# A change to a kernel

A Trainium2 kernel in Tile. Each change is traced through the code before it is run; then its result is given, and at the end why.

## The inputs

From the reference program:

~~~python
D_MODEL = 1024
BATCH = 1
SEQ = 512
DEPTH = 2
GRID_W = 64
CTX_LEN = 256
N_MIXERS = 2
N_CONV_LAYERS = (DEPTH + 1) // 2
N_ATTN_LAYERS = DEPTH // 2
CONV_WIDTH = 31
HEAD_DIM = 64
N_HEADS = D_MODEL // HEAD_DIM
N_KV_HEADS = N_HEADS // 4
GQA_GROUP = N_HEADS // N_KV_HEADS
QKV_DIM = (N_HEADS + 2 * N_KV_HEADS) * HEAD_DIM
WINDOW = 128
BLOCK = 128
ROPE_BASE = 10000.0
D_FF = 2816
FFN_CONV_WIDTH = 3
EPS = 1e-6
NEG = -1e30
DEPTH_2 = 1
MIX_WIDTH = D_MODEL
ATTN_HEADS = 6
ATTN_KV_HEADS = 2
ATTN_GROUP = ATTN_HEADS // ATTN_KV_HEADS
ATTN_WIDTH = ATTN_HEADS * HEAD_DIM
ATTN_KV_WIDTH = ATTN_KV_HEADS * HEAD_DIM
BLOCK_Q = 128
N_BUCKETS = 32
MAX_EXACT = N_BUCKETS // 2
MAX_DISTANCE = WINDOW
RWKV_HEADS = 6
RWKV_HEAD_DIM = 64
RWKV_WIDTH = RWKV_HEADS * RWKV_HEAD_DIM
D_DECAY_LORA = 32
D_AAA_LORA = 32
D_MV_LORA = 16
D_GATE_LORA = 64
RWKV_SHIFT_COLS = 3 * RWKV_WIDTH + D_DECAY_LORA + D_AAA_LORA + D_GATE_LORA
MEM_TOKENS = 256
MEM_HEADS = 4
CONV_WIDTH_2 = 3
def setup_inputs(seed=0):
    out = dict(first_inputs(seed))
    for name, value in second_inputs(seed + 1).items():
        if name != "x":
            out[name + "_2"] = value
    return out
def setup_inputs(seed=0):
    import zlib
    import numpy as np
    out = dict(_drawn_inputs(seed))
    spreads = {}
    factors = {'norm1_g': 3.09,
     'conv_b_pw1': 8.0,
     'conv_b_dw': 4.605,
     'conv_ln_g': 2.749,
     'conv_ln_b': 7.936,
     'conv_b_pw2': 4.519,
     'attn_sink': 64.0,
     'ffn_b_dw': 4.151,
     'attn_q_norm_2': 5.678,
     'attn_k_norm_2': 5.225,
     'attn_sinks_2': 41.488,
     'rwkv_w2_2': 8.394,
     'rwkv_k_k_2': 26.946,
     'rwkv_ln_b_2': 33.91,
     'mem_norm_g_2': 6.989,
     'mem_q_norm_2': 8.0,
     'mem_k_norm_2': 8.0,
     'conv_b_2': 11.91,
     'rel_bias_2': 4.381,
     'rwkv_a2_2': 3.026,
     'rwkv_k_a_2': 4.545,
     'rwkv_ln_w_2': 6.387,
     'ffn_norm_g_2': 2.743}
    for name, (base, spread) in spreads.items():
        noise = np.random.default_rng([zlib.crc32(name.encode()), seed]).standard_normal(out[name].shape)
        drawn = base * np.exp(spread * noise) if base else spread * noise
        out[name] = jnp.asarray(drawn.astype(out[name].dtype))
    for name, factor in factors.items():
        out[name] = (out[name] * factor).astype(out[name].dtype)
    return out
~~~

## The kernel

This version passes the check below. Parts that the changes do not touch are left out, as marked.

~~~python
import math
from contextlib import ExitStack, contextmanager
import numpy as np
import concourse.bass as bass
import concourse.tile as tile
from concourse import mybir
F32 = mybir.dt.float32
F32R = mybir.dt.float32r
AF = mybir.ActivationFunctionType
ALU = mybir.AluOpType
AX = mybir.AxisListType
PSUM = bass.MemoryType.PSUM
D = 1024
KT = D // 128
SEQ = 512
# ... lines 16 to 18 left out
FT = DFF // 128
EPS = 1e-6
GN_EPS = 64e-5
L2_EPS = 1e-12
# ... lines 23 to 40 left out
def build(tc, ins, out, stop=None, dbg=None):
# ... lines 42 to 44 left out
def _build(ctx, tc, ins, out, stop, dbg):
    nc = tc.nc
    pe, act, dve, pool, sp = nc.tensor, nc.scalar, nc.vector, nc.gpsimd, nc.sync
    def mkpool(name, bufs=1, **kw):
# ... lines 49 to 54 left out
    cur.bufs, cur.tags, cur.done, cur.st = {}, {}, [0] * KT, None
# ... lines 56 to 72 left out
    def ps(cols=512, tag="mm", parts=128):
        n = cur.turn.get(tag, 0)
        cur.turn[tag] = n + 1
        p, bufs = cur.tags[tag][n % len(cur.tags[tag])]
        return p.tile([parts, cols], F32, tag=tag, bufs=bufs, name=tag)
    def wk(cols, tag, bufs=1, dt=F32, parts=128, first=False):
        p, bufs = cur.sm, cur.bufs.get(tag, bufs)
        if cur.st and tag in ("cv", "u"):
            n = cur.turn.get(tag, 0)
            cur.turn[tag] = n + 1
            p, bufs = (cur.st, 2) if first or n % bufs < 2 else (p, bufs - 2)
        return p.tile([parts, cols], dt, tag=tag, bufs=bufs, name=tag)
    def early(k):
        return tc.high_priority(offset=max(0, tc.cur_priority - cur.done[k]))
    vec = cst.tile([128, NV], F32, name="vec")
    sp.dma_start(out=vec, in_=ins["vecs"])
    ident = cst.tile([128, 128], F32, name="ident")
    sp.dma_start(out=ident, in_=ins["ident"])
    ones = cst.tile([128, 2], F32, name="ones")
# ... lines 92 to 94 left out
    def V(name, i=0, n=1):
        o, c = _VOFF[name]
        assert i + n <= c
        return vec[:, o + i : o + i + n]
    cur.nw, cur.early_w = 0, False
    def load_unit(src, u, cols=2048):
        raw = cur.wp.tile([128, 2048], F32, tag="raw", bufs=cur.raw, name="raw")
        sp.dma_start(out=raw[:, :cols], in_=src[u][:, :cols])
        return raw
    def split_w(raw, h, p=None):
        part = raw[:, h * 1024 : (h + 1) * 1024]
# ... lines 106 to 109 left out
        hi = p.tile([128, 1024], F32R, tag="wh", bufs=n, name="wh")
        lo = p.tile([128, 1024], F32R, tag="wl", bufs=n, name="wl")
# ... lines 112 to 116 left out
        raw = cur.wa.tile([128, 1024], F32, tag="raw", bufs=1, name="raw")
        sp.dma_start(out=raw, in_=wup[0][:, 0:1024])
        return split_w(raw, 0, cur.wa)
    def mm3(pieces, w, xs, first, last, mcol, kept=lambda x: x):
        whi, wlo = w
        xhi, xlo = xs
        c = slice(mcol, mcol + 128)
        for p, s in pieces:
            kept(pe.matmul(p, whi[:, c], xhi[:, s], start=first, stop=False))
        for p, s in pieces:
            kept(pe.matmul(p, whi[:, c], xlo[:, s], start=False, stop=False))
        for p, s in pieces:
            kept(pe.matmul(p, wlo[:, c], xhi[:, s], start=False, stop=last))
# ... lines 130 to 132 left out
    def stats_R(tiles, T, pre=None):
        nt = T // 128
        S = None
        for k, row in enumerate(tiles):
# ... lines 137 to 148 left out
        pc = ps(nt, tag="aux")
# ... lines 150 to 152 left out
    def rstd_from(pc, nt, scale=1.0 / D, eps=eps_t):
        r = (cur.st or cur.sm).tile([128, 8], F32, tag="rs", bufs=4, name="rs")
        act.activation(out=r[:, :nt], in_=pc, func=AF.Sqrt, scale=scale, bias=eps)
        dve.reciprocal(out=r[:, :nt], in_=r[:, :nt])
# ... lines 157 to 160 left out
            pb = ps(n * 128, tag="aux")
# ... lines 162 to 164 left out
    def rms_R(tiles, T, R=None):
        pc, nt = stats_R(tiles, T)
# ... lines 167 to 173 left out
    def ffn(first, h, X, R, wup, wdn, fw, fb, T, shifted, g2, finish=None, CH=2, hook=None):
# ... lines 175 to 229 left out
                raw = cur.wp.tile([128, 2048], F32, tag="raw", bufs=cur.raw, name="raw")
# ... lines 231 to 238 left out
        def down(fs):
# ... lines 240 to 245 left out
            for m in range(KT):
# ... lines 247 to 251 left out
                for i, (p, _) in enumerate(pieces):
                    hs = h[m][i]
# ... lines 254 to 279 left out
    hl = [hlp.tile([128, SEQ], F32, name=f"hl{k}") for k in range(KT)]
# ... lines 281 to 288 left out
    def new_X(T=TOK + 2):
# ... lines 290 to 292 left out
    mod = [cst.tile([128, 48, 2], F32, name=f"mod{i}") for i in range(2)]
    def load_ada(cb, kp):
        t = cur.sm.tile([128, 2, 512], F32, tag="ra", bufs=2, name="ra")
        sp.dma_start(out=t, in_=ins["ada1"][cb, kp])
        return t
    def ada_pe(u, scp):
        g, k = divmod(u, KT)
        if k == 0:
            cur.ada = ps(512, tag="aux")
        p = cur.ada
        t = load_unit(ins["ada0"], u)
        for q in range(4):
            pe.matmul(p[32 * q : 32 * q + 32], scp[:, k], t[:, q * 512 : (q + 1) * 512], start=k == 0, stop=k == KT - 1, tile_position=(0, 32 * q))
        if k < KT - 1:
            return
        row = wk(512, "arow", 1)
        act.copy(out=row, in_=p)
        pc = ps(512, tag="aux")
        for f in range(4):
            pe.transpose(pc[:, f * 128 : (f + 1) * 128], row[:, f * 128 : (f + 1) * 128], ident)
        dve.tensor_tensor(
            out=mod[0][:, g * 16 : g * 16 + 16, :].rearrange("p (q f) t -> p q f t", q=4),
            in0=pc.rearrange("p (f q t) -> p q f t", f=4, q=4)[:, :, :, 0:2],
            in1=V("ada_b0", g * 16, 16).rearrange("p (q f) -> p q f", q=4).unsqueeze(3).to_broadcast([128, 4, 4, 2]), op=ALU.add)
    def ada_dve(i, units):
        for cb in range(12):
            both = cb < 4
            acc = [wk(512, f"ac{q}") for q in range(2 if both else 1)]
            for kp in range(4):
                t = load_ada(cb, kp)
                for q in range(2):
                    k = 2 * kp + q
                    for n, a in enumerate(acc):
                        if k == 0:
                            dve.tensor_scalar(out=a, in0=t[:, q, :], scalar1=sc2[:, k, n : n + 1], scalar2=None, op0=ALU.mult)
                        else:
# ... lines 329 to 339 stand in the diff
        for q in range(n):
            dve.scalar_tensor_tensor(out=t[:, :, q], in0=mod[i][:, chunk * 8 : chunk * 8 + 8, q], scalar=1.0, in1=V(g, 0, 8), op0=ALU.add, op1=ALU.mult)
        return t
    def shift_cols(X, i, chunk, n=2):
        for k in range(KT):
            s = mod[i][:, chunk * 8 + k, :] if n == 2 else mod[i][:, chunk * 8 + k, 0:1].to_broadcast([128, 2])
            act.activation(out=X[k][0][:, 0:2], in_=s, func=AF.Copy)
            dve.tensor_tensor(out=X[k][1][:, 0:2], in0=s, in1=X[k][0][:, 0:2], op=ALU.subtract)
    VW = 832
    C0 = SEQ + 30
    SW = C0 + CTX + 16
    AW = C0 + CTX
    FILL = (0, 2, 2, 2, 2, 1, 1, 1, 1)
    NPE = (4, 4, 4, 4, 4, 4, 4, 5)
    ORD = (8, 'x', 9, 10, 'q', 11)
    LAT, CT = slice(0, SEQ), slice(SEQ, TOK)
    cur.raw, cur.w = 3, 3
    psa = ctx.enter_context(ExitStack())
    psa.enter_context(banks("ab_p2", ss=1))
    psa.enter_context(banks("ab_p0", mm=5))
    psa.enter_context(banks("ab_p1", aux=2))
    with sub("a_x", "xp"), sub("a_w", "wp"), sub("a_s", "sm"):
# ... lines 362 to 372 left out
        S = None
        for k in range(KT):
# ... lines 375 to 377 left out
            if S is None:
                S = q
            else:
                S2 = wk(AW, "accp", 2)[:, 0:TOK]
                dve.tensor_tensor(out=S2, in0=S, in1=q, op=ALU.add)
                S = S2
        pc = ps(6)
# ... lines 385 to 388 left out
        dve.reciprocal(out=r[:, :6], in_=r[:, :6])
        for i0, n in ((0, 4), (4, 2)):
            pb = ps(n * 128)
# ... lines 392 to 400 left out
        w0 = {h: split_w(raw0, h) for h in (1, 0)}
        X = new_X(TOK)
# ... lines 403 to 409 left out
        def pw2_weights(ms):
            ws = []
# ... lines 412 to 421 left out
        shifts, parts = {}, {}
        dwt = wk(512, "dwt")
        sp.dma_start(out=dwt, in_=ins["dwt"])
# ... lines 425 to 501 left out
                p = ps(a.stop - a.start, tag="aux")
# ... lines 503 to 552 left out
        last = diagonals(KT - 1)
# ... lines 554 to 566 left out
        X = new_X(TOK)
        tiles = [(ps(512), ps(256)) for _ in range(3)]
# ... lines 569 to 610 left out
        X = new_X()
# ... lines 612 to 625 left out
        for _ in steps:
# ... lines 627 to 634 left out
    cur.raw, cur.w, cur.early_w = 2, 2, False
# ... lines 636 to 638 left out
    XC = [[cur.xp.tile([128, CTX], F32R, name=f"xc{n}{k}") for n in "hl"] for k in range(KT)]
    kvs.enter_context(sub("c_r", "sm", side="right"))
    cur.bufs = {"u": 2, "cv": 2}
# ... lines 642 to 651 left out
    cr = cur.sm
# ... lines 653 to 655 left out
    cur.bufs = {}
# ... lines 657 to 660 left out
    sp.dma_start(out=rope, in_=ins["rope"])
    mask = wk(640 + 512, "mask")
    sp.dma_start(out=mask, in_=ins["mask1"])
    nsink = wk(16, "nsink")
    act.mul(out=nsink, in_=V("sink1", 0, 16), mul=-1.0)
# ... lines 666 to 673 left out
        pa = pieces[0][0]
        s2 = cr.tile([128, 2], F32, tag="s2", bufs=3, name="s2")
        act.copy(out=s2, in_=pa[:, 0:2])
        for n, (p, _, s) in enumerate(pieces):
# ... lines 678 to 688 left out
        return cr.tile([128, cols], F32, tag=tag, bufs=2, name=tag)
# ... lines 690 to 705 left out
                pt = ps(n * 128, tag="aux")
# ... lines 707 to 727 left out
        raw = load_unit(ins["qkv"], g)
# ... lines 729 to 733 left out
            rotate(u, cq.tile([128, 512], F32, tag="sw", bufs=1, name="sw"))
# ... lines 735 to 783 left out
                pt = ps(512, tag="aux")
# ... lines 785 to 791 left out
                ob[g] = [cur.oa.tile([128, 1024], F32R, tag=n, bufs=3, name=n).rearrange("p (j t) -> p j t", j=2) for n in ("oh", "ol")]
# ... lines 793 to 796 left out
        def wo(g, cols=512, tags=("mm",)):
# ... lines 798 to 802 left out
                    p = (ps(512) if t == "mm" else ps(1024, tag="sc"))[:, 0:cols]
# ... lines 804 to 823 left out
    blk2 = cst.tile([128, 2], F32, name="blk2")
    sp.dma_start(out=blk2, in_=ins["blk2"])
# ... lines 826 to 837 left out
        pb = ps(T, tag="aux")
# ... lines 839 to 843 left out
        pc = ps(n, tag="aux")
# ... lines 845 to 847 left out
        dve.reciprocal(out=r[:, :n], in_=r[:, :n])
# ... lines 849 to 862 left out
        pt = ps(nt * 128, tag="aux")
        for t in range(nt):
            pe.transpose(pt[:, t * 128 : (t + 1) * 128], src[:, t * 128 : (t + 1) * 128], ident)
        act.copy(out=dst, in_=pt.rearrange("p (t g d) -> p t g d", t=nt, g=2))
    hl1 = [[t] for t in hl]
    mkp = ctx.enter_context(ExitStack())
    mkv = mkp.enter_context(tc.tile_pool(name="mkv", bufs=1, side="right", reuse_waits="tile"))
# ... lines 870 to 873 left out
    cur.raw, cur.w = 3, 4
    with (sub("d_a", "wa"), sub("d_x", "xp"), sub("d_s", "sm"), sub("d_m", "mem"), sub("d_g", "gt"), sub("d_w", "wp"),
          banks("d_p2", aux=2), banks("d_p1", mm=3), banks("d_p0", mm=3)):
        X = new_X(SEQ + 2)
# ... lines 878 to 919 left out
    lora = wk(512, "lora")
    mixp = cur.sm
    oa = [wk(512, "of", 5) for k in range(5)]
# ... lines 923 to 927 left out
    cur.raw, cur.w, cur.early_w = 2, 2, False
    def tm(cols, tag, bufs, dt=F32):
        return mixp.tile([128, cols], dt, tag=tag, bufs=bufs, name=tag)
    def wa(cols, tag, bufs=1, dt=F32, parts=128):
# ... lines 932 to 939 left out
        act.mul(out=gq[:, i : i + 1], in_=V(n), mul=0.125)
    bias = wa(6 * 256, "bias").rearrange("p (h j) -> p h j", h=6)
    oneh = tm(384, "lw", 1)[0:33]
    sp.dma_start(out=oneh, in_=ins["onehot"])
    rb = wa(6, "rb", parts=33)
    dve.memset(rb[32:33], -1e30)
    sp.dma_start(out=rb[0:32], in_=ins["rel_bias"])
# ... lines 947 to 955 left out
        sp.dma_start(out=bias, in_=skew)
    def soft_tail(P, l4, W):
        dve.reciprocal(out=l4[:, : len(P)], in_=l4[:, : len(P)])
# ... lines 959 to 961 left out
    def soft_sink(qts, kt, masks, sinks, sink4, W):
        n = len(qts)
        m4, n4, l4, e4 = wa(4, "m4", 3), wa(4, "n4", 3), wa(4, "l4", 3), wa(4, "e4", 3)
        P = []
# ... lines 966 to 978 left out
    def soft_plain(q, hi, lo):
        m4, n4, l4 = wa(4, "m4", 3), wa(4, "n4", 3), wa(4, "l4", 3)
        P = []
# ... lines 982 to 994 left out
    def transposed(P, j):
        n = 128 * len(P)
        pt = ps(n, tag="tr")
# ... lines 998 to 1000 left out
        act.copy(out=t, in_=pt)
        return t
    def memory_attention(i):
        P = [soft_plain(qm[x], mkh[x], mkl[x]) for x in (2 * i, 2 * i + 1)]
        po = ps(512, tag="po")
        for j in range(2):
            p = [transposed(x, j) for x in P]
            for e in range(2):
                pe.matmul(po[64 * e : 64 * e + 64], mva[i][:, j, e], p[e], start=j == 0, stop=j == 1)
        act.copy(out=oa[3 + i], in_=po)
    def sliding_attention(b):
        c = slice(b * 128, (b + 1) * 128)
        k0 = max(b - 1, 0) * 128
        W = (b + 1) * 128 - k0
        P = []
        for g in range(2):
            hs = [3 * g + i for i in range(3)]
            P += soft_sink([qa[x][:, c] for x in hs], (kah[g][:, k0 : k0 + W], kal[g][:, k0 : k0 + W]), [bias[:, x, 256 - W :] for x in hs], [V("sink2", x) for x in hs], V("sink2", 3 * g, 3), W)
        po = ps(384, tag="po")
        nt = W // 128
        p = [[transposed(P[e::2], j) for e in range(2)] for j in range(nt)]
        for g, parts in ((0, ((0, slice(0, 256)), (1, slice(0, 128)))), (1, ((1, slice(128, 384)), (0, slice(256, 384))))):
            for j in range(nt):
                for e, s in parts:
                    pe.matmul(po[64 * e : 64 * e + 64, s], vaa[:, k0 // 128 + j, g], p[j][e][:, s], start=j == 0, stop=j == nt - 1)
        for i in range(3):
            act.copy(out=oa[i][:, c], in_=po[:, i * 128 : (i + 1) * 128])
    E05 = float(np.exp(np.float32(-0.5)))
    rc1 = tm(640, "rc1", 1)
    reset, blk1 = rc1[:, 0:512], rc1[:, 512:640]
    gn_t = tm(1, "gn_t", 1)
    dve.memset(gn_t, GN_EPS)
    def v4(x):
# ... lines 1034 to 1040 stand in the diff
            return prp.tile([128, cols], F32, tag=tag, name=tag) if i == 1 else tm(cols, tag0 or tag, 4 if tag0 else 1)
# ... lines 1042 to 1102 stand in the diff
        o.KT, o.BT = [tp(512, n, "q") for n in ("KT", "BT")]
# ... lines 1104 to 1113 stand in the diff
        for k in range(KT):
            with early(k):
                split_scaled(hl[k], X[k][0], X[k][1], fm[:, k : k + 1])
        pc, _ = stats_R(hl1, SEQ)
        r1 = rstd_from(pc, 4)
        pc, _ = stats_R(hl1, SEQ, V("fg", 0, 8))
        t = wk(4, "t4", 2)
        dve.tensor_tensor(out=t, in0=pc, in1=r1[:, :4], op=ALU.mult)
        dve.tensor_tensor(out=t, in0=t, in1=r1[:, :4], op=ALU.mult)
        r2 = rstd_from(t, 4)
        dve.tensor_tensor(out=r2[:, :4], in0=r2[:, :4], in1=r1[:, :4], op=ALU.mult)
        R = wk(512, "R")
        bcast_tokens(r2, 4, R)
        R1 = wk(512, "R1")
        bcast_tokens(r1, 4, R1)
        def shifted(u, m, dst):
            d = wk(514, "cv", 3)
            pool.tensor_tensor(out=d[:, :512], in0=u[:, 0:512], in1=u[:, 1:513], op=ALU.subtract)
            dve.scalar_tensor_tensor(out=dst, in0=d[:, :512], scalar=V("mu", m), in1=u[:, 1:513], op0=ALU.mult, op1=ALU.add)
        order = [("qm", 0), ("qm", 1), ("ka", 0), ("va", 0)] + [("qa", i) for i in range(3)] + [("l", 0)] + [(n, i) for i in range(3) for n in "kvr"]
        products = {}
        def product(n):
            raw = cur.wp.tile([128, 1024], F32, tag="raw", bufs=cur.raw, name="raw")
            sp.dma_start(out=raw, in_=ins["w_in"][n])
            products[n] = ps(512, tag=ETAG[n] if n < len(ETAG) else "mm")
            gemm_up([(products[n], slice(0, 512))], split_w(raw, 0), X)
        for n in range(len(ETAG)):
            product(n)
        for n, (name, i) in enumerate(order):
# ... lines 1143 to 1154 left out
            if name in ("l", "r", "k", "v"):
                shifted(u, {"r": 0, "k": 3, "v": 6, "l": 9}[name] + i, lora if name == "l" else rkv[name][i])
                if n == PREPN:
                    sp.dma_start(out=rc1, in_=ins["rwc"][:, 0:640])
                    lw = tm(384, "lw", 1)
# ... lines 1160 to 1167 left out
                    m4k, eye64, pair = rc[0][:, 0:256], rc[0][:, 256:320], rc[0][:, 320:384]
                    lev = [rc[0][:, 384 + 64 * i : 448 + 64 * i] for i in range(2)] + [rc[1][:, 64 * i : 64 * i + 64] for i in range(3)]
# ... lines 1170 to 1189 left out
    cur.bufs = {}
    if stop == "e":
        for k in range(KT):
            dump(f"h{k}", hl[k])
        for k in range(5):
            dump(f"oa{k}", oa[k])
# ... lines 1196 to 1201 left out
    st = [first_prep, B(), B()]
    att.close()
    mix.enter_context(sub("e_r", "sm"))
    mix.enter_context(banks("r_p0", mm=2, aux=2))
    mix.enter_context(banks("r_p1", rw=RW, **({"wo": 1} if RW == 3 else {})))
    obh, obl = [[mixp.tile([128, 512], F32R, tag=f"{n}{i}", name=f"ob{n}{i}") for i in range(3)] for n in "rk"]
    def ftmp():
        return wk(512, "f", 4)
    def rw():
        return ps(512, tag="rw")
    def nmt(dt=F32):
        return wk(1024, "NM", 9, dt=dt)
    hs = [slice(0, 64), slice(64, 128)]
# ... lines 1215 to 1290 stand in the diff
        pzx = [ps(512), ps(512)]
        for e in range(2):
            hr = hs[e]
            for n in range(8):
# ... lines 1295 to 1409 stand in the diff
        for _ in range(n):
            next(g, None)
# ... lines 1412 to 1492 stand in the diff
        return
    mix.close()
    mkp.close()
    cur.raw, cur.w = 3, 4
    with (sub("g_a", "wa"), sub("g_x", "xp"), sub("g_t", "st"), sub("g_s", "sm"), sub("g_g", "gt"), sub("g_w", "wp"),
          banks("g_p2", aux=2), banks("g_p1", mm=2), banks("g_p0", mm=4)):
        X = new_X(SEQ)
        with early(0):
            first = first_up(ins["up2"])
        for k in range(KT):
            with early(k):
                split_scaled(hl[k], X[k][0], X[k][1], V("ffn_g", k))
        R = rms_R(hl1, SEQ)
        ffn(first, hl1, X, R, ins["up2"], ins["dn2"], "f2_w", "f2_b", SEQ, False, None, finish=lambda m: sp.dma_start(out=out[m], in_=hl[m]))
# ... lines 1507 to 1532 left out
def _rwkv_consts():
    i, j = np.arange(128)[:, None], np.arange(128)[None, :]
    parts = [np.broadcast_to(np.arange(512)[None] % 64 != 0, (128, 512)), i // 64 == j // 64]
# ... lines 1536 to 1596 left out
    ins = {k: nc.dram_tensor(f"in_{k}", v.shape, mybir.dt.from_np(v.dtype), kind="ExternalInput").ap() for k, v in arrays.items()}
# ... lines 1598 to 1603 left out
~~~

## The check

Each version is built for the chip and then run in the instruction-level simulator with its race detector on. The run must end, and the outputs must be finite and agree with the reference within bounds. A version can fail by a data race, a semaphore race, a deadlock, NaN or inf, wrong values, a read of memory that it has not written, or a refusal by the build. The simulator fills memory that was never written with NaN and refuses most reads of bytes that still belong to an earlier tile. Tile gives a tile its slot at its first write; tiles of one tag take their slots in the order in which the code first writes them, while other ready work may be reordered; a deadlock over slots is found when the kernel is built.

## Change 1, to the kernel above

~~~diff
--- before.py
+++ after.py
@@ -329,11 +329,17 @@
                             dve.scalar_tensor_tensor(out=a, in0=t[:, q, :], scalar=sc2[:, k, n : n + 1], in1=a, op0=ALU.mult, op1=ALU.add)
                 if kp < 3:
                     yield
-            pc = ps(8, tag="aux")
+            w = 128 * len(acc)
+            p = ps(w, tag="aux")
             for n, a in enumerate(acc):
                 for q in range(4):
-                    pe.matmul(pc[:, n * 4 + q : n * 4 + q + 1], a[:, q * 128 : (q + 1) * 128], ones[:, 0:1], start=True, stop=True)
-                dve.tensor_tensor(out=mod[i][:, cb * 4 : cb * 4 + 4, n], in0=pc[:, n * 4 : n * 4 + 4], in1=V(f"ada_b{i}", cb * 4, 4), op=ALU.add)
+                    pe.matmul(p[32 * q : 32 * q + 32, n * 128 : n * 128 + 128], ones[:, 0:1].to_broadcast([128, 32]), a[:, q * 128 : (q + 1) * 128], start=True, stop=True, tile_position=(0, 32 * q))
+            row = wk(256, "arow", 1)[:, 0:w]
+            act.copy(out=row, in_=p)
+            pt = ps(w, tag="aux")
+            for n in range(len(acc)):
+                pe.transpose(pt[:, n * 128 : n * 128 + 128], row[:, n * 128 : n * 128 + 128], ident)
+                dve.tensor_tensor(out=mod[i][:, cb * 4 : cb * 4 + 4, n], in0=pt[:, n * 128 : n * 128 + 128 : 32], in1=V(f"ada_b{i}", cb * 4, 4), op=ALU.add)
             yield
     def gain(name, g, i, chunk, n=2):
         t = cst.tile([128, KT, 2], F32, name=name)
@@ -1034,7 +1040,7 @@
         return x.rearrange("p (t c) -> p t c", t=4)
     def prep(i, o):
         mm = "mm" if i else "aux"
-        kept = tc.keep_in_program_order if i else lambda x: x
+        K = tc.keep_in_program_order if i else lambda x: x
         def work():
             return prp.tile([128, 512], F32, tag="t", bufs=5, name="t") if i else tmp()
         def tp(cols, tag, tag0=None):
@@ -1042,61 +1048,66 @@
         def turned(src, dst):
             pt = ps(512, tag="aux")
             for b in range(4):
-                kept(pe.transpose(pt[:, b * 128 : (b + 1) * 128], src(b), ident))
+                K(pe.transpose(pt[:, b * 128 : (b + 1) * 128], src(b), ident))
             if dst is None:
-                act.copy(out=o.RH[:, :, :, 0:64], in_=pt.rearrange("p (t e c) -> p t e c", t=4, e=2))
+                K(act.copy(out=o.RH[:, :, :, 0:64], in_=pt.rearrange("p (t e c) -> p t e c", t=4, e=2)))
             else:
-                act.copy(out=dst, in_=pt)
+                K(act.copy(out=dst, in_=pt))
         ic = slice(i * 128, (i + 1) * 128)
         r, k, v = rkv["r"][i], rkv["k"][i], rkv["v"][i]
         q = work()
-        act.activation(out=q, in_=k, func=AF.Square, scale=V("k_k", i))
+        K(act.activation(out=q, in_=k, func=AF.Square, scale=V("k_k", i)))
+        pw = ps(512, tag=mm)
+        K(pe.matmul(pw, lw[0:32, ic], lora[0:32], start=True, stop=True, tile_position=(0, 0)))
+        sw = work()
+        K(act.activation(out=sw, in_=pw, func=AF.Sigmoid, bias=V("w0", i)))
+        pa = ps(512, tag=mm)
+        K(pe.matmul(pa, lw[32:64, ic], lora[32:64], start=True, stop=True, tile_position=(32, 0)))
+        a = work()
+        K(act.activation(out=a, in_=pa, func=AF.Sigmoid, bias=V("a0", i)))
+        yield
         pc = ps(8, tag="aux")
         for b in range(4):
-            kept(pe.matmul(pc[:, 2 * b : 2 * b + 2], q[:, b * 128 : (b + 1) * 128], blk2, start=True, stop=True))
+            K(pe.matmul(pc[:, 2 * b : 2 * b + 2], q[:, b * 128 : (b + 1) * 128], blk2, start=True, stop=True))
+        L = work()
+        K(dve.tensor_tensor_scan(out=L, data0=reset, data1=sw, initial=0.0, op0=ALU.mult, op1=ALU.add))
         rn = tm(8, "rn", 2)
-        act.activation(out=rn, in_=pc, func=AF.Sqrt)
-        dve.tensor_scalar(out=rn, in0=rn, scalar1=L2_EPS, scalar2=None, op0=ALU.max)
-        dve.reciprocal(out=rn, in_=rn)
+        K(act.activation(out=rn, in_=pc, func=AF.Sqrt))
+        yield
+        K(dve.tensor_scalar(out=rn, in0=rn, scalar1=L2_EPS, scalar2=None, op0=ALU.max))
+        K(dve.reciprocal(out=rn, in_=rn))
         x = q
-        dve.tensor_copy(out=x.rearrange("p (c d) -> p c d", d=64), in_=rn.unsqueeze(2).to_broadcast([128, 8, 64]))
-        pw = ps(512, tag=mm)
-        kept(pe.matmul(pw, lw[0:32, ic], lora[0:32], start=True, stop=True, tile_position=(0, 0)))
-        sw = work()
-        act.activation(out=sw, in_=pw, func=AF.Sigmoid, bias=V("w0", i))
-        pa = ps(512, tag=mm)
-        kept(pe.matmul(pa, lw[32:64, ic], lora[32:64], start=True, stop=True, tile_position=(32, 0)))
-        a = work()
-        act.activation(out=a, in_=pa, func=AF.Sigmoid, bias=V("a0", i))
-        L = work()
-        dve.tensor_tensor_scan(out=L, data0=reset, data1=sw, initial=0.0, op0=ALU.mult, op1=ALU.add)
-        yield
+        K(dve.tensor_copy(out=x.rearrange("p (c d) -> p c d", d=64), in_=rn.unsqueeze(2).to_broadcast([128, 8, 64])))
+        K(pool.tensor_tensor(out=sw, in0=L, in1=sw, op=ALU.subtract))
+        lam = work()
+        K(act.activation(out=lam, in_=L, func=AF.Exp, scale=-E05))
+        o.lend = tm(8, "lend", 3)
+        K(act.copy(out=o.lend, in_=lam[:, 63:512:64]))
+        o.AR = AR = tp(1024, "AR").rearrange("p (t s c) -> p t s c", t=4, s=2)
+        K(pool.tensor_tensor(out=AR[:, :, 1], in0=v4(r), in1=v4(lam), op=ALU.mult))
+        yield
+        K(act.activation(out=L, in_=L, func=AF.Exp, scale=E05))
         pb = ps(512, tag="aux")
         for b in range(4):
-            kept(pe.transpose(pb[:, b * 128 : (b + 1) * 128], x[:, b * 128 : (b + 1) * 128], ident))
+            K(pe.transpose(pb[:, b * 128 : (b + 1) * 128], x[:, b * 128 : (b + 1) * 128], ident))
         kkn = q
-        dve.scalar_tensor_tensor(out=kkn, in0=pb, scalar=V("k_k", i), in1=k, op0=ALU.mult, op1=ALU.mult)
-        pool.tensor_tensor(out=sw, in0=L, in1=sw, op=ALU.subtract)
-        lam = work()
-        act.activation(out=lam, in_=L, func=AF.Exp, scale=-E05)
-        o.lend = tm(8, "lend", 3)
-        act.copy(out=o.lend, in_=lam[:, 63:512:64])
-        act.activation(out=L, in_=L, func=AF.Exp, scale=E05)
-        act.activation(out=sw, in_=sw, func=AF.Exp, scale=-E05)
+        K(dve.scalar_tensor_tensor(out=kkn, in0=pb, scalar=V("k_k", i), in1=k, op0=ALU.mult, op1=ALU.mult))
+        K(act.activation(out=sw, in_=sw, func=AF.Exp, scale=-E05))
+        yield
+        t = lam
+        K(pool.tensor_tensor(out=t, in0=kkn, in1=a, op=ALU.mult))
+        K(dve.tensor_scalar(out=a, in0=a, scalar1=-1.0, scalar2=V("k_a", i), op0=ALU.add, op1=ALU.mult))
+        K(dve.scalar_tensor_tensor(out=a, in0=a, scalar=1.0, in1=k, op0=ALU.add, op1=ALU.mult))
+        yield
+        K(dve.tensor_tensor(out=AR[:, :, 0], in0=v4(kkn), in1=v4(sw), op=ALU.mult))
+        o.kt = kt = tm(512, "kt", 1)
+        K(dve.tensor_tensor(out=kt, in0=a, in1=L, op=ALU.mult))
         o.VT = tp(512, "VT", "q")
         turned(lambda b: v[:, b * 128 : (b + 1) * 128], o.VT)
-        o.AR = AR = tp(1024, "AR").rearrange("p (t s c) -> p t s c", t=4, s=2)
-        dve.tensor_tensor(out=AR[:, :, 0], in0=v4(kkn), in1=v4(sw), op=ALU.mult)
-        pool.tensor_tensor(out=AR[:, :, 1], in0=v4(r), in1=v4(lam), op=ALU.mult)
-        pool.tensor_tensor(out=kkn, in0=kkn, in1=a, op=ALU.mult)
+        yield
         o.bt = bt = tm(512, "bt", 1)
-        dve.tensor_tensor(out=bt, in0=kkn, in1=L, op=ALU.mult)
-        dve.tensor_scalar(out=a, in0=a, scalar1=-1.0, scalar2=V("k_a", i), op0=ALU.add, op1=ALU.mult)
-        dve.scalar_tensor_tensor(out=a, in0=a, scalar=1.0, in1=k, op0=ALU.add, op1=ALU.mult)
-        o.kt = kt = tm(512, "kt", 1)
-        dve.tensor_tensor(out=kt, in0=a, in1=L, op=ALU.mult)
-        dve.scalar_tensor_tensor(out=a, in0=a, scalar=V("r_k", i), in1=r, op0=ALU.mult, op1=ALU.mult)
-        yield
+        K(dve.tensor_tensor(out=bt, in0=t, in1=L, op=ALU.mult))
+        K(dve.scalar_tensor_tensor(out=a, in0=a, scalar=V("r_k", i), in1=r, op0=ALU.mult, op1=ALU.mult))
         o.RH = tp(1024, "RH").rearrange("p (t e c) -> p t e c", t=4, e=2)
         turned(lambda b: AR[:, b, 0], None)
         yield
@@ -1104,10 +1115,11 @@
         turned(lambda b: kt[:, b * 128 : (b + 1) * 128], o.KT)
         yield
         turned(lambda b: bt[:, b * 128 : (b + 1) * 128], o.BT)
+        yield
         pb = ps(512, tag=mm)
-        kept(pe.matmul(pb, blk1, a, start=True, stop=True))
+        K(pe.matmul(pb, blk1, a, start=True, stop=True))
         o.bonus = tp(512, "bonus", "q")
-        dve.tensor_tensor(out=o.bonus, in0=pb, in1=v, op=ALU.mult)
+        K(dve.tensor_tensor(out=o.bonus, in0=pb, in1=v, op=ALU.mult))
     cur.bufs = {"u": 4, "cv": 4}
     with sub("e_x", "xp"), sub("e_w", "wp"), sub("e_t", "sm"):
         X = new_X(SEQ)
@@ -1215,76 +1227,72 @@
     bq = [(b, hs[q], slice(b * 64, b * 64 + 64)) for b in range(4) for q in range(2)]
     def c4(x):
         return x.rearrange("p (b c) -> p b c", c=64)
+    K = tc.keep_in_program_order
     def grams(i, o):
-        kept = tc.keep_in_program_order if i else lambda x: x
-        o.NM = [nmt() for e in range(2)]
-        o.NM, o.X, o.XT = [x.rearrange("p (b m c) -> p b m c", b=4, m=4) for x in o.NM], [], []
-        pks = []
+        o.NM = [nmt().rearrange("p (b m c) -> p b m c", b=4, m=4) for e in range(2)]
+        o.X, o.XT = [], []
         for e in range(2):
             hr, NM = hs[e], o.NM[e]
             for b in range(4):
                 if b % 2 == 0:
-                    p2 = ps(512)
+                    p2 = ps(512, tag="rw" if i else "mm")
                 p = p2[:, b % 2 * 256 : b % 2 * 256 + 256]
                 for x, s in ((o.kt, 0), (o.bt, 128)):
                     for q in range(2):
                         ch = slice(b * 128 + 64 * q, b * 128 + 64 * q + 64)
-                        kept(pe.matmul(p[hs[q], s : s + 128], x[hr, ch], o.AR[hr, b, :, 64 * q : 64 * q + 64], start=True, stop=True))
+                        K(pe.matmul(p[hs[q], s : s + 128], x[hr, ch], o.AR[hr, b, :, 64 * q : 64 * q + 64], start=True, stop=True))
                 if b % 2:
-                    dve.tensor_tensor(out=NM[:, b - 1 : b + 1].rearrange("p b m c -> p b (m c)"), in0=p2.rearrange("p (b x) -> p b x", b=2),
-                                      in1=m4k.unsqueeze(1).to_broadcast([128, 2, 256]), op=ALU.mult)
-            pool.tensor_tensor(out=NM[:, :, 2], in0=NM[:, :, 2], in1=eye64.unsqueeze(1).to_broadcast([128, 4, 64]), op=ALU.add)
+                    K(dve.tensor_tensor(out=NM[:, b - 1 : b + 1].rearrange("p b m c -> p b (m c)"), in0=p2.rearrange("p (b x) -> p b x", b=2),
+                                        in1=m4k.unsqueeze(1).to_broadcast([128, 2, 256]), op=ALU.mult))
+            K(pool.tensor_tensor(out=NM[:, :, 2], in0=NM[:, :, 2], in1=eye64.unsqueeze(1).to_broadcast([128, 4, 64]), op=ALU.add))
             XT = wk(256, f"XT{e}", 3)
-            pool.tensor_tensor(out=c4(XT), in0=NM[:, :, 2], in1=pair.unsqueeze(1).to_broadcast([128, 4, 64]), op=ALU.mult)
+            K(pool.tensor_tensor(out=c4(XT), in0=NM[:, :, 2], in1=pair.unsqueeze(1).to_broadcast([128, 4, 64]), op=ALU.mult))
             o.XT.append(XT)
             yield
         for e in range(2):
             pk = ps(256, tag="aux")
             for b, r, c in bq:
-                kept(pe.matmul(pk[r, c], o.NM[e][r, b, 0], o.VT[r, b * 128 + 64 * e : b * 128 + 64 * e + 64], start=True, stop=True))
-            pks.append(pk)
+                K(pe.matmul(pk[r, c], o.NM[e][r, b, 0], o.VT[r, b * 128 + 64 * e : b * 128 + 64 * e + 64], start=True, stop=True))
             X = wk(256, f"X{e}", 2)
             pt = rw()[:, 0:256]
             for b, r, c in bq:
-                kept(pe.matmul(pt[r, c], o.XT[e][r, c], ident[r, r], start=True, stop=True))
-            act.copy(out=X, in_=pt)
-            act.copy(out=o.RH[:, :, e, 64:128], in_=c4(pks[e]))
+                K(pe.matmul(pt[r, c], o.XT[e][r, c], ident[r, r], start=True, stop=True))
+            K(act.copy(out=X, in_=pt))
+            K(act.copy(out=o.RH[:, :, e, 64:128], in_=c4(pk)))
             o.X.append(X)
             yield
     def levels(o):
-        kept = tc.keep_in_program_order
         for l in range(5):
             T = []
             for e in range(2):
                 p = rw()[:, 0:256]
                 for b, r, c in bq:
-                    kept(pe.matmul(p[r, c], o.NM[e][r, b, 2], o.X[e][r, c], start=True, stop=True))
+                    K(pe.matmul(p[r, c], o.NM[e][r, b, 2], o.X[e][r, c], start=True, stop=True))
                 T.append(wk(256, f"T{e}", 2))
-                dve.tensor_tensor(out=c4(T[e]), in0=c4(p), in1=lev[l].unsqueeze(1).to_broadcast([128, 4, 64]), op=ALU.mult)
+                K(dve.tensor_tensor(out=c4(T[e]), in0=c4(p), in1=lev[l].unsqueeze(1).to_broadcast([128, 4, 64]), op=ALU.mult))
             yield
             for e in range(2):
                 X, XT = o.X[e], o.XT[e]
                 if l < 4:
                     p = rw()[:, 0:256]
                     for b, r, c in bq:
-                        kept(pe.matmul(p[r, c], XT[r, c], T[e][r, c], start=True, stop=True))
+                        K(pe.matmul(p[r, c], XT[r, c], T[e][r, c], start=True, stop=True))
                     o.X[e] = wk(256, f"X{e}", 2)
-                    act.copy(out=o.X[e], in_=p)
+                    K(act.copy(out=o.X[e], in_=p))
                 p = rw()[:, 0:256]
                 for b, r, c in bq:
-                    kept(pe.matmul(p[r, c], T[e][r, c], XT[r, c], start=True, stop=True))
+                    K(pe.matmul(p[r, c], T[e][r, c], XT[r, c], start=True, stop=True))
                 o.XT[e] = wk(256, f"XT{e}", 3)
-                dve.tensor_copy(out=o.XT[e], in_=p)
+                K(dve.tensor_copy(out=o.XT[e], in_=p))
             yield
     def finish(i, o):
-        kept = tc.keep_in_program_order
         G = []
         for e in range(2):
             p = rw()
             for b, r, c in bq:
-                kept(pe.matmul(p[r, b * 128 : (b + 1) * 128], o.XT[e][r, c], o.RH[r, b, e], start=True, stop=True))
+                K(pe.matmul(p[r, b * 128 : (b + 1) * 128], o.XT[e][r, c], o.RH[r, b, e], start=True, stop=True))
             g = wk(512, f"G{e}", 1)
-            act.mul(out=g, in_=p, mul=-1.0)
+            K(act.mul(out=g, in_=p, mul=-1.0))
             G.append(v4(g))
         yield
         half = lambda x, q: x.rearrange("p (b q c) -> p b q c", b=4, q=2)[:, :, q]
@@ -1295,115 +1303,140 @@
                 cr, b = hs[n % 2], n // 2
                 pz, px = pzx[n % 2][hr, b * 64 : b * 64 + 64], pzx[n % 2][hr, 256 + b * 64 : 320 + b * 64]
                 vc = slice(b * 128 + 64 * e, b * 128 + 64 * e + 64)
-                kept(pe.matmul(pz, G[e][cr, b, 0:64], o.BT[cr, vc], start=True, stop=True))
-                kept(pe.matmul(px, o.BT[cr, vc], G[e][cr, b, 64:128], start=True, stop=False))
-                kept(pe.matmul(px, o.KT[cr, vc], o.VT[cr, vc], start=False, stop=True))
-            yield
+                K(pe.matmul(pz, G[e][cr, b, 0:64], o.BT[cr, vc], start=True, stop=True))
+                K(pe.matmul(px, o.BT[cr, vc], G[e][cr, b, 64:128], start=True, stop=False))
+                K(pe.matmul(px, o.KT[cr, vc], o.VT[cr, vc], start=False, stop=True))
         lend = o.lend
         AT, S, XS = ftmp(), ftmp(), ftmp()
         for q in range(2):
-            dve.tensor_tensor(out=half(XS, q), in0=pzx[q][:, 256:512].rearrange("p (b c) -> p b c", b=4), in1=lend[:, q::2].unsqueeze(2).to_broadcast([128, 4, 64]), op=ALU.mult)
-        act.copy(out=S[:, 64:128], in_=XS[:, 0:64])
+            K(dve.tensor_tensor(out=half(XS, q), in0=pzx[q][:, 256:512].rearrange("p (b c) -> p b c", b=4), in1=lend[:, q::2].unsqueeze(2).to_broadcast([128, 4, 64]), op=ALU.mult))
+        K(act.copy(out=S[:, 64:128], in_=XS[:, 0:64]))
         for q in (1, 0):
-            dve.tensor_tensor(out=half(AT, q), in0=pzx[q][:, 0:256].rearrange("p (b c) -> p b c", b=4), in1=eye64.unsqueeze(1).to_broadcast([128, 4, 64]), op=ALU.add)
+            K(dve.tensor_tensor(out=half(AT, q), in0=pzx[q][:, 0:256].rearrange("p (b c) -> p b c", b=4), in1=eye64.unsqueeze(1).to_broadcast([128, 4, 64]), op=ALU.add))
+        yield
         pq = [rw()[:, 0:256] for _ in range(2)]
         for n, (b, r, c) in enumerate(bq):
             for e in range(2):
-                kept(pe.matmul(pq[n % 2][hs[e], c], G[e][r, b, 0:64], o.NM[e][r, b, 3], start=True, stop=True))
+                K(pe.matmul(pq[n % 2][hs[e], c], G[e][r, b, 0:64], o.NM[e][r, b, 3], start=True, stop=True))
         QT = ftmp()
         for q in range(2):
-            dve.tensor_tensor(out=half(QT, q), in0=c4(pq[q]), in1=o.AR[:, :, 1, 64 * q : 64 * q + 64], op=ALU.add)
-        yield
+            K(dve.tensor_tensor(out=half(QT, q), in0=c4(pq[q]), in1=o.AR[:, :, 1, 64 * q : 64 * q + 64], op=ALU.add))
+        yield
+        def state(m):
+            p = ps(64, tag="aux")
+            for e in range(2):
+                K(pe.matmul(p[hs[e]], AT[hs[e], m * 64 : m * 64 + 64], S[hs[e], m * 64 : m * 64 + 64], start=True, stop=True))
+            K(dve.scalar_tensor_tensor(out=S[:, m * 64 + 64 : m * 64 + 128], in0=p, scalar=lend[:, m : m + 1], in1=XS[:, m * 64 : m * 64 + 64], op0=ALU.mult, op1=ALU.add))
         py = [ps(256) for _ in range(2)]
         for n, (b, r, c) in enumerate(bq):
+            if n % 2 == 0 and n:
+                state(n // 2)
+                yield
             for e in range(2):
-                kept(pe.matmul(py[n % 2][hs[e], c], G[e][r, b, 64:128], o.NM[e][r, b, 3], start=True, stop=False))
+                K(pe.matmul(py[n % 2][hs[e], c], G[e][r, b, 64:128], o.NM[e][r, b, 3], start=True, stop=False))
             for e in range(2):
-                kept(pe.matmul(py[n % 2][hs[e], c], o.VT[r, b * 128 + 64 * e : b * 128 + 64 * e + 64], o.NM[e][r, b, 1], start=False, stop=True))
-            if n < 7:
-                if n % 2 == 0:
-                    continue
-                m = (n + 1) // 2
-                p = ps(64, tag="aux")
-                for e in range(2):
-                    kept(pe.matmul(p[hs[e]], AT[hs[e], m * 64 : m * 64 + 64], S[hs[e], m * 64 : m * 64 + 64], start=True, stop=True))
-                dve.scalar_tensor_tensor(out=S[:, m * 64 + 64 : m * 64 + 128], in0=p, scalar=lend[:, m : m + 1], in1=XS[:, m * 64 : m * 64 + 64], op0=ALU.mult, op1=ALU.add)
-                yield
-        g = G[1].rearrange("p t c -> p (t c)")
-        y = G[0].rearrange("p t c -> p (t c)")
+                K(pe.matmul(py[n % 2][hs[e], c], o.VT[r, b * 128 + 64 * e : b * 128 + 64 * e + 64], o.NM[e][r, b, 1], start=False, stop=True))
+        y, g = [G[e].rearrange("p t c -> p (t c)") for e in range(2)]
+        state(4)
         for q in range(2):
-            act.copy(out=half(y, q), in_=c4(py[q]))
-        for m in range(4, 7):
-            p = ps(64, tag="aux")
-            for e in range(2):
-                kept(pe.matmul(p[hs[e]], AT[hs[e], m * 64 : m * 64 + 64], S[hs[e], m * 64 : m * 64 + 64], start=True, stop=True))
-            dve.scalar_tensor_tensor(out=S[:, m * 64 + 64 : m * 64 + 128], in0=p, scalar=lend[:, m : m + 1], in1=XS[:, m * 64 : m * 64 + 64], op0=ALU.mult, op1=ALU.add)
-            yield
+            K(act.copy(out=half(y, q), in_=c4(py[q])))
+        yield
         pg = ps(512)
-        kept(pe.matmul(pg, lw[64:128, i * 128 : (i + 1) * 128], lora[64:128], start=True, stop=True))
-        dve.scalar_tensor_tensor(out=o.bonus, in0=o.bonus, scalar=V("ln_b2", i), in1=pg, op0=ALU.add, op1=ALU.mult)
-        act.mul(out=g, in_=pg, mul=V("ln_w2", i))
+        K(pe.matmul(pg, lw[64:128, i * 128 : (i + 1) * 128], lora[64:128], start=True, stop=True))
+        state(5)
+        K(act.mul(out=g, in_=pg, mul=V("ln_w2", i)))
+        K(dve.scalar_tensor_tensor(out=o.bonus, in0=o.bonus, scalar=V("ln_b2", i), in1=pg, op0=ALU.add, op1=ALU.mult))
+        yield
+        state(6)
+        yield
         pc = rw()
         for n in range(1, 8):
             for e in range(2):
-                kept(pe.matmul(pc[hs[e], n * 64 : n * 64 + 64], S[hs[e], n * 64 : n * 64 + 64], QT[hs[e], n * 64 : n * 64 + 64], start=True, stop=True))
-        dve.tensor_tensor(out=y[:, 64:512], in0=pc[:, 64:512], in1=y[:, 64:512], op=ALU.add)
+                K(pe.matmul(pc[hs[e], n * 64 : n * 64 + 64], S[hs[e], n * 64 : n * 64 + 64], QT[hs[e], n * 64 : n * 64 + 64], start=True, stop=True))
+        K(dve.tensor_tensor(out=y[:, 64:512], in0=pc[:, 64:512], in1=y[:, 64:512], op=ALU.add))
         yield
         pm = ps(512)
-        kept(pe.matmul(pm, blk1, y, start=True, stop=True))
-        dve.scalar_tensor_tensor(out=y, in0=pm, scalar=-1.0 / 64, in1=y, op0=ALU.mult, op1=ALU.add)
+        K(pe.matmul(pm, blk1, y, start=True, stop=True))
+        K(dve.scalar_tensor_tensor(out=y, in0=pm, scalar=-1.0 / 64, in1=y, op0=ALU.mult, op1=ALU.add))
         q = ftmp()
-        act.activation(out=q, in_=y, func=AF.Square)
+        K(act.activation(out=q, in_=y, func=AF.Square))
         yield
         pc = ps(8, tag="aux")
         for b in range(4):
-            kept(pe.matmul(pc[:, 2 * b : 2 * b + 2], q[:, b * 128 : (b + 1) * 128], blk2, start=True, stop=True))
+            K(pe.matmul(pc[:, 2 * b : 2 * b + 2], q[:, b * 128 : (b + 1) * 128], blk2, start=True, stop=True))
         rn = wk(8, "rn", 2)
-        act.activation(out=rn, in_=pc, func=AF.Sqrt, scale=1.0 / 64, bias=gn_t)
-        dve.reciprocal(out=rn, in_=rn)
+        K(act.activation(out=rn, in_=pc, func=AF.Sqrt, scale=1.0 / 64, bias=gn_t))
+        K(dve.tensor_tensor(out=y, in0=y, in1=g, op=ALU.mult))
+        yield
+        K(dve.reciprocal(out=rn, in_=rn))
         x = q
-        dve.tensor_copy(out=x.rearrange("p (c d) -> p c d", d=64), in_=rn.unsqueeze(2).to_broadcast([128, 8, 64]))
-        dve.tensor_tensor(out=y, in0=y, in1=g, op=ALU.mult)
-        yield
+        K(dve.tensor_copy(out=x.rearrange("p (c d) -> p c d", d=64), in_=rn.unsqueeze(2).to_broadcast([128, 8, 64])))
         pb = ps(512, tag="aux")
         for b in range(4):
-            kept(pe.transpose(pb[:, b * 128 : (b + 1) * 128], x[:, b * 128 : (b + 1) * 128], ident))
-        dve.tensor_tensor(out=y, in0=pb, in1=y, op=ALU.mult)
-        dve.tensor_tensor(out=y, in0=y, in1=o.bonus, op=ALU.add)
-        act.activation(out=obh[i], in_=y, func=AF.Copy)
-        dve.tensor_tensor(out=obl[i], in0=y, in1=obh[i], op=ALU.subtract)
+            K(pe.transpose(pb[:, b * 128 : (b + 1) * 128], x[:, b * 128 : (b + 1) * 128], ident))
+        yield
+        K(dve.tensor_tensor(out=y, in0=pb, in1=y, op=ALU.mult))
+        K(dve.tensor_tensor(out=y, in0=y, in1=o.bonus, op=ALU.add))
+        K(act.activation(out=obh[i], in_=y, func=AF.Copy))
+        K(dve.tensor_tensor(out=obl[i], in0=y, in1=obh[i], op=ALU.subtract))
         if stop == "f":
             dump(f"ob{i}", y)
     def w_out_attention():
-        xs = []
-        for k in range(5):
-            xs.append((wk(512, "oh", 5, F32R), tm(512, "of", 5, F32R) if k else wk(512, "ol", 1, F32R)))
-            act.activation(out=xs[k][0], in_=oa[k], func=AF.Copy)
-            dve.tensor_tensor(out=xs[k][1], in0=oa[k], in1=xs[k][0], op=ALU.subtract)
+        order = (3, 4, 0, 1, 2)
+        xs, raws, ws = {}, {}, {}
+        def load(m):
+            raws[m] = wk(640, "wr", 2)
+            sp.dma_start(out=raws[m], in_=ins["w_oa"][m])
+        def split(m):
+            ws[m] = wk(640, "wh", 2, dt=F32R), wk(640, "wl", 2, dt=F32R)
+            K(act.activation(out=ws[m][0], in_=raws[m], func=AF.Copy))
+            K(dve.tensor_tensor(out=ws[m][1], in0=raws[m], in1=ws[m][0], op=ALU.subtract))
+        def part(n):
+            k = order[n]
+            xs[k] = wk(512, "oh", 5, F32R), tm(512, "of", 5, F32R) if n else wk(512, "ol", 1, F32R)
+            K(act.activation(out=xs[k][0], in_=oa[k], func=AF.Copy))
+            K(dve.tensor_tensor(out=xs[k][1], in0=oa[k], in1=xs[k][0], op=ALU.subtract))
+        load(0)
+        load(1)
+        yield
+        split(0)
+        part(0)
+        yield
+        part(1)
+        yield
         for m in range(KT):
-            raw, hi, lo = wk(640, "wr"), wk(640, "wh", dt=F32R), wk(640, "wl", dt=F32R)
-            sp.dma_start(out=raw, in_=ins["w_oa"][m])
-            act.activation(out=hi, in_=raw, func=AF.Copy)
-            dve.tensor_tensor(out=lo, in0=raw, in1=hi, op=ALU.subtract)
             p = ps(512, tag="wo")
-            for k in (3, 4, 0, 1, 2):
-                mm3([(p, slice(0, 512))], (hi, lo), xs[k], k == 3, k == 2, k * 128, tc.keep_in_program_order)
-                if k == 2:
-                    dve.tensor_tensor(out=hl[m], in0=p, in1=hl[m], op=ALU.add)
+            for n, k in enumerate(order):
+                mm3([(p, slice(0, 512))], ws[m], xs[k], n == 0, n == 4, k * 128, K)
+                if m == 0 and n < 3:
+                    part(n + 2)
+                if m < KT - 1 and n == 2:
+                    split(m + 1)
+                if m < KT - 2 and n == 3:
+                    load(m + 2)
+                if n == 4:
+                    K(dve.tensor_tensor(out=hl[m], in0=p, in1=hl[m], op=ALU.add))
                 yield
     def w_out(n):
-        hi, lo = nmt(F32R), nmt(F32R)
-        for s in (slice(0, 512), slice(512, 1024)):
-            raw = wk(640, "wr")[:, 0:512]
-            sp.dma_start(out=raw, in_=ins["w_ob"][n][:, s])
-            act.activation(out=hi[:, s], in_=raw, func=AF.Copy)
-            dve.tensor_tensor(out=lo[:, s], in0=raw, in1=hi[:, s], op=ALU.subtract)
-        return hi, lo
-    def w_out_add(n, w, tag="wo", kept=tc.keep_in_program_order):
+        w = nmt(F32R), nmt(F32R)
+        halves = slice(0, 512), slice(512, 1024)
+        raws = []
+        for s in halves:
+            raws.append(wk(640, "wr", 2)[:, 0:512])
+            sp.dma_start(out=raws[-1], in_=ins["w_ob"][n][:, s])
+        yield w
+        for s, raw in zip(halves, raws):
+            K(act.activation(out=w[0][:, s], in_=raw, func=AF.Copy))
+            K(dve.tensor_tensor(out=w[1][:, s], in0=raw, in1=w[0][:, s], op=ALU.subtract))
+            yield w
+    def w_out_add(parts, tags, kept):
         for m in range(KT):
-            p = ps(512, tag=tag)
-            mm3([(p, slice(0, 512))], w, (obh[n], obl[n]), True, True, m * 128, kept)
-            dve.tensor_tensor(out=hl[m], in0=p, in1=hl[m], op=ALU.add)
+            p = ps(512, tag=tags[m % len(tags)])
+            for i, (n, w) in enumerate(parts):
+                mm3([(p, slice(0, 512))], w, (obh[n], obl[n]), i == 0, i == len(parts) - 1, m * 128, kept)
+                if i < len(parts) - 1:
+                    yield
+            kept(dve.tensor_tensor(out=hl[m], in0=p, in1=hl[m], op=ALU.add))
             cur.done[m] = tc.cur_priority
             yield
     def go(g, n=1):
@@ -1412,81 +1445,94 @@
     def done(g):
         for _ in g:
             pass
-    done(grams(0, st[0]))
-    P1, W = prep(1, st[1]), w_out_attention()
-    go(P1)
+    def turn(F, G):
+        go(F)
+        go(G)
+        go(W)
+        go(F)
+        go(G)
+        go(W)
+        go(F)
+        go(G)
+        go(W)
+        go(F)
+        go(G)
+        go(F)
+    P, W = prep(1, st[1]), w_out_attention()
+    G = grams(0, st[0])
+    go(W)
+    go(G, 2)
+    go(P)
+    go(G)
+    go(W)
+    go(G)
     L = levels(st[0])
-    for l in range(10):
+    go(L)
+    go(P)
+    go(W)
+    go(L)
+    go(P)
+    for n in range(4):
         go(L)
         go(W)
-        if l in (2, 5, 7, 9):
-            go(P1)
-    G, F0 = grams(1, st[1]), finish(0, st[0])
-    go(F0)
+        go(P)
+        go(L)
+        go(W)
+        go(P)
+    done(P)
     go(W, 2)
-    done(P1)
-    go(F0, 2)
-    go(G)
-    go(F0)
-    P2 = prep(2, st[2])
-    go(P2)
-    go(G)
-    go(F0)
-    go(G)
-    go(F0)
-    go(G)
-    go(F0)
-    done(G)
+    F = finish(0, st[0])
+    turn(F, grams(1, st[1]))
+    P = prep(2, st[2])
     L = levels(st[1])
-    for l in range(10):
+    for n in range(10):
         go(L)
-        go(F0)
-        if l in (1, 3, 5, 7):
-            go(P2)
-        if l > 4 or l % 2 == 0:
-            go(W)
-    done(F0)
-    done(P2)
-    G, F1 = grams(2, st[2]), finish(1, st[1])
-    go(F1)
-    go(G)
-    go(F1, 2)
-    go(G)
-    go(F1)
-    go(G)
-    go(F1)
-    go(G)
-    go(F1)
-    done(G)
-    w0 = w_out(0)
+        go(F)
+        go(P)
+        go(W)
+    done(P)
+    done(F)
+    F = finish(1, st[1])
+    turn(F, grams(2, st[2]))
+    w = [w_out(n) for n in range(2)]
+    hold = [next(w[0]), None]
     L = levels(st[2])
-    for l in range(10):
+    for n in range(10):
         go(L)
-        go(F1)
-        if l > 2 or l % 2 == 0:
-            go(W)
-    done(F1)
-    w1, w2 = w_out(1), w_out(2)
-    F2 = finish(2, st[2])
-    go(F2)
-    go(W, 2)
-    for _ in range(4):
-        go(F2)
+        go(F)
+        if n in (2, 3):
+            go(w[0])
+        if n == 4:
+            hold[1] = next(w[1])
+        if n in (6, 7):
+            go(w[1])
+        go(W)
+    done(F)
+    F = finish(2, st[2])
+    go(F)
+    go(W)
+    go(F)
+    go(W)
+    w2 = w_out(2)
+    last = next(w2)
+    go(F)
+    go(W)
+    go(w2)
+    go(F)
+    go(w2)
     done(W)
-    A0, A1 = w_out_add(0, w0), w_out_add(1, w1)
-    for _ in range(5):
-        go(F2)
-        go(A0)
-    go(F2)
-    go(A0, 3)
-    go(F2)
-    go(A1, 3)
-    go(F2)
-    go(A1, 3)
-    done(F2)
-    done(A0)
-    done(A1)
-    done(w_out_add(2, w2, "mm", lambda x: x))
+    A = w_out_add([(n, hold[n]) for n in range(2)], ("wo", "rw"), K)
+    for n in range(5):
+        go(F)
+        go(A)
+    for n in range(3):
+        go(F)
+        go(A, 2)
+    go(F)
+    go(A, 4)
+    done(F)
+    done(A)
+    done(w_out_add([(2, last)], ("mm",), lambda x: x))
     if stop == "f":
         for k in range(KT):
             dump(f"h{k}", hl[k])
~~~

### Trace

1. Hunks in order.
 - `ada_dve`: column sums go through `p`, SBUF `row` (tag `arow`) and `pt`; two `aux` tiles replace one.
 - `prep`: `K` wraps every engine's work when `i` is nonzero; the body is reordered with 9 yields; `t = lam` is reused; PSUM tags `mm`/`aux`, SBUF tags `t`, `q`, `AR`, `RH`, `kt`, `bt`.
 - `grams`: everything goes through `K`; `p2` moves to tag `rw` for `i` > 0.
 - `levels`: `K` throughout.
 - `finish`: `K` throughout, yields moved, `state(m)` factored out; `mm` holds `pzx`, `py`, `pg`, `pm`.
 - `w_out_attention`: loads, splits and parts are staggered; `wr`, `wh`, `wl` get 2 buffers.
 - `w_out`, `w_out_add`: generators; tags `wr`, `NM`, `wo`, `rw`, `mm`.
 - Driver: `turn` and a new interleaving of F, G, P, L, W.

2. `ada_dve`. Stationary ones [128, 32] and moving `a` [128, 128] give 32 equal rows at partitions 32q. The output start 32q matches `tile_position=(0, 32 * q)`, which is the Trainium skill's rule in "TensorE: Matmul & The Clock Gate". All 128 rows of `p` are written before `act.copy`. After the transpose, `pt[j, 32q]` is the sum for column q*128+j. The slice `n*128 : n*128+128 : 32` yields q = 0..3, matching `mod[i][:, cb*4 : cb*4+4, n]`. For `w` = 256 a row takes 1 KiB, within one bank. Each matmul is its own start/stop group, so cleared bits harm nothing. The values close.

3. `prep` values. `sw` becomes L - sw before `L` is overwritten by Exp. `lam` is read by `o.lend` and `AR[:, :, 1]` before `t = lam` is written. `t = kkn*a` reads `a` before `a` is rewritten. `kt` reads `a` before the `r_k` product. Work tiles number q, sw, a, L, lam = 5, equal to `bufs=5`. The driver of `prep(0)` is left out, so whether it fits nine yields cannot be settled.

4. `wr` slots. Can `w_out`'s loads block `split`? W segments are 1, 2, 3, then 4+5m+n. Before the last level loop W has run 1+1+1+8+2+3+10+3 = 29 segments, so m=5, n=0. Raw 6 is loaded and unsplit. `next(w[0])` takes one slot and its second half needs raw 6's. `split(6)` is segment 31, at loop n=1, ahead of the `w[0]` splits at n=2 and 3. Raw 7 is loaded at n=2 after the first half is split. `next(w[1])` at n=4 needs raw 7's slot for its second half. `split(7)` is segment 36 at n=6, ahead of that half's split at n=7. This closes.

5. `NM` slots, 9. The twelve tiles are NM0, NM1, NM2, w0, w1, w2, two each. The tenth, eleventh and twelfth reuse NM0 and NM1 slots, all read for the last time in the `py` loops of `finish(0)` and `finish(1)`. Those loops end before `w[1]` and `w2` are written. Tag `of`: `part(0)` writes `ol` and frees `oa[3]`, and each later part uses a slot freed by an earlier one. This closes if a freed slot can be taken.

6. `finish` segments, counted by yields:
 - F1: `G`.
 - F2: `pzx`, `XS`, `AT`.
 - F3: `pq`, `QT`.
 - F4: `py = [ps(256) for _ in range(2)]`, matmuls n=0, 1, `state(1)`.
 - F5: n=2, 3, `state(2)`.
 - F6: n=4, 5, `state(3)`.
 - F7: n=6, 7, `state(4)`, then `K(act.copy(out=half(y, q), in_=c4(py[q])))`.
 - F8: `pg`, and so on to F14.
 The chain S[1] → S[2] … `state(6)` → S[7] matches the old one. Both `py` tiles are first written in F4 (n=0 writes `py[0]`, n=1 writes `py[1]`) and are not read until F7.

7. `mm` slots. `banks("r_p0", mm=2, aux=2)` gives two, and `ps(256)` defaults to tag `mm`. So from F4 until the copies of F7 both `mm` slots belong to `py`. Does anything kept need `mm` in between?
 `turn` calls go(F) five times, so F1 to F5 are emitted. Its G is `grams(1)`, whose `p2` now uses `rw`, and whose later tiles use `aux` and `rw`. No conflict arises inside `turn`.

8. The next loop is `for n in range(10): go(L); go(F); go(P); go(W)` with `P = prep(2, st[2])`.
 At n=0, go(F) emits F6 (matmuls 4, 5 and `state(3)`), and `py` stays live. go(P) emits P1: `pw = ps(512, tag=mm)` with `mm = "mm"` because i = 2, then `K(pe.matmul(pw, ...))`, and likewise `pa`.
 At n=1, go(F) emits F7 with `K(pe.matmul(py[n % 2]...))` for n=6, 7 and the copies that release `py`.

9. Can `pw` get a slot in some other way? Its first write is the kept matmul on TensorE, and it needs a free `mm` slot. Both are held by `py[0]` and `py[1]`. Release needs F7's ACT copies, which need F7's TensorE matmuls. Those are wrapped in the same `K = tc.keep_in_program_order` and come later than `pw`'s matmul in program order. So the `pw` matmul waits for `py`'s release, and the `py` matmuls wait behind the `pw` matmul. The ACT side repeats this: the kept Sigmoid of `pw` stands before the kept copies of `py`.
 A spare `mm` bank elsewhere? With `RW == 3` the banks are 2 + 2 + 3 + 1 = 8, all that "PSUM — Partial Sum Buffer" in the Trainium skill gives a partition, so no third `mm` bank exists.

10. Comparison with the old order, as a check on the count. There `pzx` had two yields, so four go(F0) calls ended at `QT`. The first go(P2), which holds `pw` and `pa`, came exactly then, before `py` was written. The second `grams(1)` segment, which also used `mm`, came before the next go(F0). No kept `mm` request therefore fell inside the life of `py`. The new order places one there.

11. Remaining places. `prep(1)` ends before `finish(0)` starts, so its `mm` tiles are safe. `prep(2)`'s q-tag tiles: VT comes at n=5 after F7 (n=1), and the bonus at n=9 after F14 (n=8). The third loop has no P beside F. `w_out_add` uses `wo` and `rw`, and `mm` in its last call, each released by its own add. `wr`, `wh` and `wl` together grow by 3 × 2560 = 7680 bytes. The total cannot be formed, because the pools for `prp`, `mkv` and `rc` are left out.

12. Weighing. Values and the other tags close on what is printed; the space total and `prep(0)`'s driver stay open. The cycle in steps 7 to 9 does not depend on timing: two `mm` slots held by `py`, a kept `pw` matmul that needs one, and the releasing matmuls kept behind it. The forecast is a slot deadlock, found when the kernel is built.

Verdict before the run: it deadlocks (chance of passing: 8 in 100).

### Result

The version deadlocked.

~~~text
DeadlockException: Deadlock detected!
Tile wr_17780 (needed by I-17781, InstDMACopy from kernel.py::1389) is waiting for a slot of tag 'wr' (without tag= or offset=, a tile's tag is its name) of pool 'e_r' (bufs=2); all of that tag's slots are held by wr_17267, wr_17553.
Tile mm_17256 (needed by I-17257, InstMatmult from kernel.py::1061) is waiting for a slot of tag 'mm' (without tag= or offset=, a tile's tag is its name) of pool 'r_p0' (bufs=2); all of that tag's slots are held by mm_17173, mm_17174.
If the tiles on a line above must be live at the same time, raise bufs= for their tag or give some of them another tag.
  line 1645, in kernel: with tile.TileContext(nc, schedule_with_timeline_sim=True) as tc:
~~~

## Trying a fix

Steps 7 to 9 found it: mm_17256 is `pw` of `prep(2)`, and mm_17173 and mm_17174 are `py`. The `wr` line follows from it, since kept splits stand behind `pw`. The first `go(P)` must come after F7, at n=1.

~~~diff
--- before.py
+++ after.py
@@ -1489,5 +1489,6 @@
         go(L)
         go(F)
-        go(P)
+        if n:
+            go(P)
         go(W)
     done(P)
~~~

At n=1, `go(F)` emits the copies that release both `py` banks before `go(P)` asks for `pw`. Nine of the ten segments of `prep(2)` then run in the loop, and `done(P)` emits the bonus, after F14 has released the old one and before `grams(2)`. Splits 4 and 5 follow, so load 6 finds a `wr` slot. The risk left is a later fault that the deadlock hid, in values or at left-out lines; it weighs less. Chance of passing: 85 in 100.

The patched version passed the check.

The run confirms that starting `prep(2)` at n=1 ends both waits; it was not run on a chip. The patch cures the fault for the check. It gives up `prep(2)` beside F6, and moves the bonus behind the loop. The cause's "must come after F7" holds only while `pw` stays in `mm`: `pw` and `pa` in `aux` is another place by the code. Nor is a place after F7 the only one: a first `go(P)` before F4, while no `py` is live, also avoids this wait by the code, and is untested.

## Why change 1 failed

The deciding rule comes from the code and the message: work kept in program order on an engine cannot overtake, and the tag has two slots. A kept first write therefore deadlocks when its slot's releasing reads, or the matmuls those reads wait for, stand on a kept queue behind that write or behind work that depends on it. Before the change the order of the driver's calls protected these lines, as step 10 recounts: `pw` and `pa` were asked for while no `py` was live.

On a chip. The build stops while the instructions are being ordered, so no program exists and nothing reaches a chip.

The trace in hindsight. The forecast was right. Steps 7 to 9 decided it. The message confirms the waiting line, tag, pool and slot count; it does not name `py`.

Step 10's comparison holds for `py`. Step 4's finding that the `wr` order closes also holds by itself; the reported `wr` wait is a consequence of the `mm` stall, which that step did not foresee.

The pass of the patched version settles the open space total of step 11 and the left-out driver of `prep(0)` in step 3 for the check. In the patched version the positions that step 11 gives for `prep(2)` move: VT comes at n=6 and the bonus in `done(P)`, still after F7 and F14. No second fault showed. Step 11 counts the pool `mkv` among the parts left out, but the line that opens it is printed; its tiles are not, so the total still could not be formed.

To carry over. When a change reorders interleaved generators whose work is kept in program order, list for each tag the tiles live at each switch, and check that no kept first write needs a slot whose release waits for work that stands, on a kept queue, behind that write or behind work that depends on it.
